# A change to a kernel

A Trainium2 kernel in raw Bass. Each change is traced through the code before it is run; then its result is given, and at the end why.

## The inputs

From the reference program:

~~~python
D_MODEL = 1024
BATCH = 1
SEQ = 512
DEPTH = 2
HEAD_DIM = 64
BLOCK = 128
DIFF_HEADS = 6
DIFF_QK_DIM = HEAD_DIM // 2
DIFF_V_DIM = HEAD_DIM
DIFF_WIDTH = DIFF_HEADS * DIFF_V_DIM
GMLP_GROUPS = 4
GMLP_GROUP_DIM = 64
GMLP_WIDTH = GMLP_GROUPS * GMLP_GROUP_DIM
CHUNK = 128
SWA_HEADS = 6
SWA_KV_HEADS = 2
SWA_GROUP = SWA_HEADS // SWA_KV_HEADS
SWA_WIDTH = SWA_HEADS * HEAD_DIM
WINDOW = 128
MIX_WIDTH = DIFF_WIDTH + GMLP_WIDTH + SWA_WIDTH
IN_SIZES = (DIFF_HEADS * 2 * DIFF_QK_DIM, DIFF_HEADS * 2 * DIFF_QK_DIM, DIFF_WIDTH,
            GMLP_WIDTH, GMLP_WIDTH,
            SWA_WIDTH, SWA_KV_HEADS * HEAD_DIM, SWA_KV_HEADS * HEAD_DIM)
IN_WIDTH = 384 + 384 + 384 + 256 + 256 + 384 + 128 + 128
D_FF = ((-(-8 * D_MODEL // 3) + 255) // 256) * 256
PLE_DIM = 256
N_ATTN_HEADS = DIFF_HEADS + SWA_HEADS
ALIBI_MAX_EXP = 8.0
EPS = 1e-6
NEG_INF = -1e30
RET_HEADS = 4
RET_DK = 128
RET_DV = 128
RET_CHUNK = 128
RET_THETA = 10000.0
DIL_HEADS = 8
DIL_DH = 64
def setup_inputs(seed=0):
    out = dict(first_inputs(seed))
    for name, value in second_inputs(seed + 1).items():
        if name != "x":
            out[name + "_2"] = value
    return out
def setup_inputs(seed=0):
    import zlib
    import numpy as np
    out = dict(_drawn_inputs(seed))
    spreads = {}
    factors = {'lam_q2': 6.723,
     'gmlp_ln_b': 4.587,
     'swa_sinks': 5.18,
     'g_ple_gate': 3.877,
     'ffn_pre_norm_2': 4.539,
     'gla_b_a_2': 5.654,
     'ffn_post_norm_2': 4.741}
    for name, (base, spread) in spreads.items():
        noise = np.random.default_rng([zlib.crc32(name.encode()), seed]).standard_normal(out[name].shape)
        drawn = base * np.exp(spread * noise) if base else spread * noise
        out[name] = __import__('jax').numpy.asarray(drawn.astype(out[name].dtype))
    for name, factor in factors.items():
        out[name] = (out[name] * factor).astype(out[name].dtype)
    return out
~~~

## The kernel

This version passes the check below. Parts that the changes do not touch are left out, as marked.

~~~python
import math
from contextlib import ExitStack
import numpy as np
import concourse.bass as bass
from concourse import mybir
F32 = mybir.dt.float32
F32R = mybir.dt.float32r
I32 = mybir.dt.int32
ACT = mybir.ActivationFunctionType
ALU = mybir.AluOpType
AX = mybir.AxisListType
P = 128
D = 1024
S = 512
KT = D // P
TB = S // P
# ... lines 17 to 22 left out
PLAIN, PAIRS_ST = 10, 17
BLOCK = UNIT // 2
A11, A12, S1, S3, S2, S4, A22 = range(7)
B11, T1, T2, B21, B22, T3, T4 = range(7)
# ... lines 27 to 40 left out
HALF = (slice(0, S // 2), slice(S // 2, S))
# ... lines 42 to 50 left out
def linears():
    out = []
    for l in range(LAYERS):
        out += [(f"a_in{l}", 18, 18, 16 if l else 8), (f"a_out{l}", 8, 0, 9), (f"a_ffn_in{l}", PLAIN, PLAIN + PAIRS_ST, 16),
                (f"a_ffn_out{l}", FT, 0, FT), (f"a_ple_up{l}", 2, 0, 0), (f"a_gate{l}", 8, 11, 8)]
    for l in range(LAYERS):
        n, cat = ((28, 8), (25, 8))[l]
        out += [(f"b_pre_in{l}", PLAIN, PLAIN + PAIRS_ST, 8 if l else 16), (f"b_pre_out{l}", FT, 0, FT),
                (f"b_mix_in{l}", n, n, 8), (f"b_mix_out{l}", 8, 0, cat),
                (f"b_post_in{l}", PLAIN, PLAIN + PAIRS_ST, 8), (f"b_post_out{l}", FT, 0, FT)]
# ... lines 61 to 89 left out
def program(nc, x_in, p_in, weights, cols_in, gmlp_in, dist_in, ident_in, rotary_in,
# ... lines 91 to 93 left out
    with ExitStack() as ctx:
# ... lines 95 to 103 left out
        x = sb("x", [P, KT, S])
        mvh = sb("mvh", [P, KT, S], F32R)
        mvl = sb("mvl", [P, KT, S], F32R)
        big, big_r = sb_shared("big", [P, 28, S], F32R, F32)
        y, y_r = sb_shared("y", [P, KT, S], F32R, F32)
# ... lines 109 to 112 left out
        scr, scr_r = sb_shared("scr", [P, 10, S], F32R, F32)
# ... lines 114 to 116 left out
        rstd_b = sb("rstd_b", [P, S])
        diag = sb("diag", [P, TB, P])
        small = sb("small", [P, 400])
        g1, u1, s1 = scr[:, 0:2, :], scr[:, 2:4, :], scr[:, 4:6, :]
        sq = scr[:, 6:10, :]
        scaled, expo = y[:, 0:4, :], y[:, 4:8, :]
        comb, ptile, onorm = scr[:, 0:2, :], scr[:, 2:4, :], scr[:, 4:6, :]
        def diff_probs(e):
            return big[:, 20 + 4 * e:24 + 4 * e, :]
        def window_probs(e):
            return scr[:, 3:10:3, :] if e else scr[:, 0:3, :]
        def diff_squares(t):
            return scr[:, 6, :] if t < 2 else big[:, 21, :]
# ... lines 130 to 132 left out
        gtmp = scr[:, 7:9, :]
        swapped, dil_out, ret_normal, ret_gated = scr[:, 0:2, :], scr[:, 4:8, :], scr[:, 0:2, :], scr[:, 8:10, :]
# ... lines 135 to 161 left out
        bank_free = sem("bank_free")
# ... lines 163 to 171 left out
        silu_done, hidden_ready = sem("silu_done"), sem("hidden_ready")
# ... lines 173 to 206 left out
        st_sum, st_hi, st_lo = sem("st_sum"), sem("st_hi"), sem("st_lo")
        st_prod, st_copy, st_u = sem("st_prod"), sem("st_copy"), sem("st_u")
# ... lines 209 to 238 left out
        def gla_normal(h):
            return scr[:, (0, 2, 8, 4)[h]:(0, 2, 8, 4)[h] + 2, :].rearrange("p a c -> p (a c)")
# ... lines 241 to 262 left out
        FIRST = [sum(a + b for a, b in WORK[:n]) for n in range(len(WORK) + 1)]
        UNIT_SLOT, UNIT_EARLY = {}, {}
        for s in range(9, 18):
            last = 8 * (s - 8) - 1
            UNIT_SLOT[s] = max(n for n in range(SLOTS) if FIRST[n] <= last and sum(WORK[n]))
# ... lines 268 to 281 left out
        OUT_TILES = ((0, "d0"), (1, "d1"), (3, "g0"), (4, "g1"), (2, "d2"))
        A_ORDER = ["d0", "d1", "w0", "g0", "g1", "w1", "d2", "w2", "w3"]
# ... lines 284 to 306 left out
        PT_ACT = [sum(pt_by_act(q) for q in range(p + 1)) for p in range(PAIRS)]
# ... lines 308 to 328 left out
        B_FIRST = [sum(a + b for a, b in B_WORK[:n]) for n in range(len(B_WORK) + 1)]
# ... lines 330 to 371 left out
        for n in NORM:
            if n in SPLIT_POST:
                parts = [(k, None) for k in range(SPLIT_FROM)] + [(k, h) for h in (0, 1) for k in range(SPLIT_FROM, KT)]
            elif n in SPLIT_PRE or n == "final":
# ... lines 376 to 383 left out
        def part(half):
            return slice(0, S) if half is None else HALF[half]
# ... lines 386 to 392 left out
        def summed_by_pe(name, half):
            if (name, half) == ("final", 1):
                return 3
            return KT - DIRECT.get(name, KT)
# ... lines 397 to 413 left out
        FFN = {n: FT * i for i, n in enumerate(("a_ffn_in0", "a_ffn_in1", "b_pre_in0", "b_post_in0", "b_pre_in1",
# ... lines 415 to 417 left out
        class Pairs:
            def __init__(self, name):
                L, i = lin[name], ffn_no(name)
                self.u0, self.e0, self.i = L.u0, L.e0, i
                self.f0 = FFN[name] + PLAIN // 2
                self.g0 = L.e0 + PLAIN
                self.sum0, self.hi0, self.lo0 = 4 * PAIRS_ST * i, (7 * PAIRS_ST + 4) * i, (7 * PAIRS_ST + 4) * i
                self.prod0, self.copy0, self.u_0 = (7 * PAIRS_ST + 3) * i, 3 * PAIRS_ST * i, PAIRS_ST * i
                self.slot0 = L.u0 + PLAIN
                self.form0 = 7 * i
                self.loads0 = (16 * ((PAIRS_ST + 1) // 2) * i, 16 * (PAIRS_ST // 2) * i)
                m = 4 if name[0] == "a" else 0
                wide = lambda t: t.rearrange("p a (b c) -> p (a b) c", c=S // 2)
                late = [wide(t[:, m + j:m + j + 2, :]) for t in (mvh, mvl) for j in (0, 2)]
                def homes(y, big, scr):
                    ys = [wide(y[:, 2 * j:2 * j + 2, :]) for j in range(1, 4)]
                    tail = [wide(big[:, FT + 2 * j:FT + 2 * j + 2, :]) for j in range(3)]
                    return {B11: ys[0], T3: ys[1], T1: ys[2], B21: tail[0], B22: tail[1], T2: tail[2],
                            T4: wide(scr[:, 6:8, :])}
                self.full, self.low = homes(y, big, scr), homes(y_r, big_r, scr_r)
                tabs = [tab_r[:, 1024 * j:1024 * (j + 1)].rearrange("p (a c) -> p a c", c=S // 2) for j in range(2)]
                pair = lambda t: t.rearrange("p (s a) (b c) -> p s (a b) c", s=2, c=S // 2)
                self.normal = [pair(y[:, 2:6, :]), pair(big[:, FT:FT + 4, :])]
                self.high = {B11: wide(scr_r[:, 8:10, :]), T1: tabs[0], T2: tabs[1]}
                self.high.update(zip((B21, B22, T3, T4), late))
            def block(self, of, form, n=1):
                at = (2 * (self.slot0 % RING) + form) % 8
                return of[:, at // 2:(at + n + 1) // 2, :].rearrange("p a b -> p (a b)")[
                    :, at % 2 * BLOCK:at % 2 * BLOCK + n * BLOCK]
            def hi(self, form, n=1):
                return self.block(w_hi, form, n)
            def lo(self, form, n=1):
                return self.block(w_lo, form, n)
            def sum(self, form, n=1):
                return self.block(w_sum, form, n)
            def raw(self, p, row, half):
                return w_raw[:, (self.slot0 + 2 * (p % 2) + row) % RING, half * BLOCK:(half + 1) * BLOCK]
            def chain_bank(self, p):
                return banks[4 if p % 2 else 6]
            def side_bank(self, p):
                return banks[5 if p % 2 else 7]
        def pair_loop(eng, first, last, body):
            with eng.Fori(0, (last - first) // 2) as t:
                for j in range(2):
                    body(t, first + j)
# ... lines 463 to 469 stand in the diff
        Z_AT = {(4, 1): (0, 1), (5, 0): (2, 3)}
        EXP_AT, LN_AT, LOG_AT = (5, 0), (6, 0), (6, 0)
        SUM_AT = {(7 + h, 0): h for h in range(GLA_H)}
        KEY_AT = {(8 + h, 1): h for h in range(GLA_H)}
        GV_AT = {(10 + i, 0): i for i in range(8)}
        KV_AT = {(12 + 2 * h, 1): (h, 0) for h in range(GLA_H)}
        KV_AT.update({(13 + 2 * h, 0): (h, 1) for h in range(GLA_H)})
        O_AT = {(13 + 2 * h, 1): (h, 0) for h in range(GLA_H)}
        O_AT.update({(14 + 2 * h, 0): (h, 1) for h in range(GLA_H)})
        STATS_AT = {(14 + 2 * h, 1): h for h in range(GLA_H)}
        NORM_AT = {(15 + 2 * h, 0): h for h in range(GLA_H)}
        TURN_AT = {(18, 1): 0, (20, 1): 1, (22, 1): 2, (24, 0): 3}
        GATED0 = 2 * LAYERS + RET_H
        block = ctx.enter_context(nc.Block())
        @block.sync
        def _(sp):
            def load(u, slot):
                return sp.dma_start(w_raw[:, slot, :], weights[bass.ds(u, 1), :, :].rearrange("u p n -> p (u n)"))
            sp.dma_start(cols[:, :], cols_in).then_inc(cols_loaded, 16)
            for u in range(RING):
                load(u, u).then_inc(w_loaded[u], 16)
                for k in ((0,), (1,), (2, 3), (4, 5, 6, 7))[u]:
                    sp.dma_start(x[:, k, :], x_in[:, k, :]).then_inc(x_loaded[k], 16)
            sp.dma_start(ident[:, :], ident_in).then_inc(consts, 16)
            def plain(c0, c1, w0, after=None):
                for c in range(c0, min(c0 + RING, c1)) if after else ():
                    p = PAIRS_ST - 1 - (PAIRS_ST - 1 - (c - c0) // 2) % 2
                    if (c - c0) % 2:
                        sp.wait_ge(st_lo, after.lo0 + 7 * (p + 1) + 2)
                    else:
                        sp.wait_ge(st_sum, after.sum0 + 4 * (p + 1))
                    load(w0 + c, c % RING).then_inc(w_loaded[c % RING], 16)
                c0 += RING if after else 0
                turns = (c1 - c0) // RING
                if turns:
                    with sp.Fori(0, turns) as t:
                        for j in range(RING):
                            sp.wait_ge(w_lo_ready, t * RING + c0 - RING + j + 1)
                            load(t * RING + w0 + c0 + j, (c0 + j) % RING).then_inc(w_loaded[(c0 + j) % RING], 16)
                for c in range(c0 + turns * RING, c1):
                    sp.wait_ge(w_lo_ready, c - RING + 1)
                    load(w0 + c, c % RING).then_inc(w_loaded[c % RING], 16)
            def pairs(name):
                L, st = lin[name], Pairs(name)
                def load_row(t, p, row):
                    slot = (st.slot0 + 2 * (p % 2) + row) % RING
                    load(t * 4 + L.w0 + PLAIN + 2 * p + row, slot).then_inc(st_loaded[p % 2][row], 16)
                for p in range(2):
                    sp.wait_ge(w_lo_ready, L.u0 + PLAIN - RING + 2 * p + 2)
                    load_row(0, p, 0)
                    load_row(0, p, 1)
                def body(t, p):
                    if p == 2:
                        sp.wait_ge(st_lo, st.lo0 + 5)
# ... lines 524 to 530 stand in the diff
                pair_loop(sp, 4, PAIRS_ST, body)
            c0, after = RING, None
            for name in [n for n in lin if in_pairs(n)]:
                L = lin[name]
                before = Pairs(after) if after else None
                plain(c0, L.u0 + PLAIN, L.w0 - L.u0, before)
                pairs(name)
                c0, after = L.u0 + PLAIN, name
            plain(c0, UNITS, lin[after].w0 - lin[after].u0 + 2 * FT - PLAIN, Pairs(after))
            for half in range(2):
                for k in range(0, KT, 2):
                    sp.wait_ge(y_ready, KT * half + k + 2)
                    sp.dma_start(y_out[:, k:k + 2, HALF[half]], y[:, k:k + 2, HALF[half]]).then_inc(out_stored, 16)
            sp.wait_ge(out_stored, 16 * KT)
        @block.gpsimd
        def _(pool):
            def split(u, slot, pieces=1):
                pool.wait_ge(w_hi_ready, u + 1)
                for i in range(pieces):
                    at = slice(i * UNIT // pieces, (i + 1) * UNIT // pieces)
                    last = nc.gpsimd.tensor_tensor(w_lo[:, slot, at], w_raw[:, slot, at],
                                                   w_hi[:, slot, at].bitcast(F32), ALU.subtract)
                last.then_inc(w_lo_ready, 1)
            def split_by_dve(n):
                pool.wait_ge(lo_by_dve, n)
                nc.gpsimd.memset(small[:, 312 + n % 8:313 + n % 8], 0.0).then_inc(w_lo_ready, 1)
                done[0] += 1
            def split_in_pieces():
                split(done[0], done[0] % RING, 2)
                done[0] += 1
            done = [0]
            def splits(until):
                u0 = done[0]
# ... lines 564 to 739 left out
        def _(act):
# ... lines 741 to 748 left out
            def square(name, i, src):
                if name in SPLIT_POST:
                    ge(act, sq_used, USED[name] + min(i - 3, RING))
                elif name == "final":
                    if i % KT >= RING:
                        act.wait_ge(sq_used, used(name, i - 3))
                elif name not in SPLIT_PRE:
                    ge(act, sq_used, USED[name] + i - 3)
                elif i % KT >= RING:
# ... lines 758 to 766 left out
            def moving_from_x(name, gain):
                L = lin[name]
                gate = name.startswith("a_gate")
                after_ffn = DOWN_BEFORE.get(name)
# ... lines 771 to 848 left out
                    square(name, k, x[:, k, :])
                for k in range(KT - 1):
                    after_unit(out, 0, k)
                    squared(k)
                act.wait_ge(mixed_free, l + 1)
                for k in range(RING):
                    moved(k)
                after_unit(out, 0, KT - 1)
                for k in range(RING, KT):
                    moved(k)
                squared(KT - 1)
            def ffn_in(name):
                L, st = lin[name], Pairs(name)
                def silu(s):
                    act.wait_ge(bank_free, L.e0 + s + 1)
                    ring = (s // 2) % 2
                    nc.scalar.activation(s1[:, ring, :], g1[:, ring, :], ACT.Silu).then_inc(silu_done, 1)
                def form_high(form):
                    order = (B11, T1, T2, T3, B22, B21, T4)
                    act.wait_ge(form_sum, st.form0 + order.index(form) + 1)
                    nc.scalar.activation(st.high[form], st.full[form], ACT.Copy).then_inc(form_hi, 1)
                def high(form, src, more=1):
                    nc.scalar.activation(st.hi(form), src, ACT.Copy).then_inc(st_hi, more)
                def raw_high(t, p, form, row, half, more=1):
                    act.wait_ge(st_loaded[p % 2][row], t * 16 + st.loads0[p % 2] + 16 * (p // 2 + 1))
                    high(form, st.raw(p, row, half), more)
                def sum_high(t, q, form, more=1):
                    act.wait_ge(st_sum, t * 8 + st.sum0 + 4 * q + (S1, S2, S4, S3).index(form) + 1)
                    high(form, st.sum(form), more)
                def product_done(t, p, n):
                    act.wait_ge(st_prod, t * 14 + st.prod0 + 7 * p + n)
                def fifth_copy(t, p):
                    product_done(t, p, 2)
# ... lines 882 to 890 stand in the diff
                    nc.scalar.activation(mvh[:, hidden_slot(name) + i, :], big[:, i, :], ACT.Copy).then_inc(mv_hi, 1)
# ... lines 892 to 903 stand in the diff
                        form_high(T4)
                    else:
                        sum_high(t, p, S3)
                    if q < PAIRS_ST:
                        raw_high(t, q, A11, 0, 0)
                    if p:
# ... lines 910 to 922 stand in the diff
                        sum_high(t, q, S2)
                        product_done(t, p, 5)
                        raw_high(t, q, A12, 0, 1)
# ... lines 926 to 936 stand in the diff
                        down_cast(1)
                def first_high(form, n, more=1):
                    act.wait_ge(st_sum, st.sum0 + n)
                    high(form, st.sum(form), more)
                for s in range(PLAIN - RING):
                    after_unit(L, 0, s)
                    if s % 2 == 0:
                        silu(s)
                    if s == 4:
                        form_high(B11)
                    if s == 5:
                        form_high(T1)
                        form_high(T2)
                act.wait_ge(unit_done, L.u0 + PLAIN - 3)
                raw_high(0, 0, A11, 0, 0, 2)
                silu(PLAIN - 4)
                act.wait_ge(unit_done, L.u0 + PLAIN - 2)
                first_high(S1, 1)
                first_high(S3, 2)
                silu(PLAIN - 2)
                first_high(S2, 3, 2)
                raw_high(0, 0, A12, 0, 1)
                first_high(S4, 4)
                act.wait_ge(unit_done, L.u0 + PLAIN)
                form_high(B21)
                form_high(B22)
                period(0, 0)
                period(0, 1)
                pair_loop(act, 2, PAIRS_ST - 2, period)
                period(0, PAIRS_ST - 2)
                period(0, PAIRS_ST - 1)
            def down_high(in_name, i):
                c, st = lin[in_name].u0 + PLAIN + i, Pairs(in_name)
                act.wait_ge(st_prod, st.prod0 + 7 * (PAIRS_ST - 1) + (5, 7, 7, 10)[i])
                weight_hi(c % RING, 16 * (c // RING + 1))
            def ffn_out(name, in_name, tail=0):
                L, f0, slot0 = lin[name], FFN[in_name], hidden_slot(name)
                def cast(t, s):
                    act.wait_ge(hidden_ready, t * RING + f0 + s + 1)
# ... lines 976 to 1127 left out
            def silus(L, tiles, unit=None):
                act.wait_ge(bank_free, L.e0 + (tiles[-1] if unit is None else unit) + 1)
                for m in tiles:
                    nc.scalar.activation(big[:, m, :], big[:, m, :], ACT.Silu).then_inc(mixer_gates, 1)
            def beside_gla(at):
                for b in Z_AT.get(at, ()):
                    act.wait_ge(z_done, b + 1)
                    chain(nc.scalar.activation(scr[:, 4 + b, :], banks[4 + b][:, :], ACT.Abs))
                for b in range(TB):
                    if at == EXP_AT:
                        chain(nc.scalar.activation(scr[:, 4 + b, :], scr[:, 4 + b, :], ACT.Exp, scale=-1.0))
                    if at == LN_AT:
                        nc.scalar.activation(scr[:, 4 + b, :], scr[:, 4 + b, :], ACT.Ln, bias=1.0).then_inc(z_soft, 1)
# ... lines 1141 to 1283 left out
        def _(dve):
# ... lines 1285 to 1354 left out
            def enter_halves(name, gain, norm, update, beside):
                L = lin[name]
                low_weights(L.u0 + 1)
                def low(k, half):
                    at = part(half)
                    dve.wait_ge(mv_hi, L.m0 + KT * half + k + 1)
                    nc.vector.scalar_tensor_tensor(out=mvl[:, k, at], in0=x[:, k, at], scalar=col(gain, k),
                                                   in1=mvh[:, k, at].bitcast(F32), op0=ALU.mult,
                                                   op1=ALU.subtract).then_inc(mv_lo, 1)
                for half in range(2):
                    spread_ready(norm, half)
                    for k in range(KT + 1):
# ... lines 1367 to 1370 left out
                        if k:
                            low(k - 1, half)
# ... lines 1373 to 1390 left out
            def enter_mixed(l):
                L, gain, mixed = lin[f"b_post_in{l}"], f"b_post{l}", add_mix(l)
                def low(k):
                    dve.wait_ge(mv_hi, L.m0 + k + 1)
                    nc.vector.scalar_tensor_tensor(out=mvl[:, k, :], in0=x[:, k, :], scalar=col(gain, k),
                                                   in1=mvh[:, k, :].bitcast(F32), op0=ALU.mult,
                                                   op1=ALU.subtract).then_inc(mv_lo, 1)
                for k in range(KT - 1):
                    mixed(k)
                low(0)
                low(1)
                mixed(KT - 1)
                for k in range(2, KT):
                    low(k)
            def ffn_in(name):
                L, f0, st = lin[name], FFN[name], Pairs(name)
                def unit(s):
                    ring = (s // 2) % 2
                    dve.wait_ge(unit_done, L.u0 + s + 1)
                    dst = (g1 if s % 2 == 0 else u1)[:, ring, :]
                    nc.vector.tensor_tensor(dst, banks[LIN[s % 4]][:, :], rstd_b[:, :], ALU.mult).then_inc(bank_free, 1)
                    if s % 2:
                        dve.wait_ge(silu_done, f0 + s // 2 + 1)
                        dve.wait_ge(bank_free, L.e0 + s + 1)
                        nc.vector.tensor_tensor(big[:, s // 2, :], s1[:, ring, :], u1[:, ring, :],
                                                ALU.mult).then_inc(hidden_ready, 1)
                def normal(k):
                    out = st.normal[k // 4][:, :, k % 4, :]
                    last = nc.vector.scalar_tensor_tensor(
                        out=out, in0=x[:, k, :].rearrange("p (a c) -> p a c", c=S // 2),
                        scalar=col(name[:-1].replace("a_ffn_in", "a_pre_ffn").replace("_in", "") + name[-1], k),
                        in1=banks[BCAST][:, :].rearrange("p (a c) -> p a c", c=S // 2), op0=ALU.mult, op1=ALU.mult)
# ... lines 1423 to 1427 left out
                def form_low(form):
                    order = (B11, T1, T2, B21, B22, T3, T4)
                    dve.wait_ge(form_hi, st.form0 + order.index(form) + 1)
                    nc.vector.tensor_tensor(st.low[form], st.full[form], st.high[form].bitcast(F32),
                                            ALU.subtract).then_inc(form_lo, 1)
                def low(form, src, more, n=1):
                    nc.vector.tensor_tensor(st.lo(form, n), src, st.hi(form, n).bitcast(F32),
                                            ALU.subtract).then_inc(st_lo, more)
                def high_ready(t, q, n):
                    dve.wait_ge(st_hi, t * 14 + st.hi0 + 7 * q + n)
                def summed(t, q, form, a, b):
                    nc.vector.tensor_tensor(st.sum(form), a, b, ALU.add).then_inc(st_sum, 1)
                def sum_ready(t, q, n):
                    dve.wait_ge(st_sum, t * 8 + st.sum0 + 4 * q + n)
                def product_done(t, p, n):
                    dve.wait_ge(st_prod, t * 14 + st.prod0 + 7 * p + n)
                def first_sum(t, q):
                    dve.wait_ge(st_loaded[q % 2][1], t * 16 + st.loads0[q % 2] + 16 * (q // 2 + 1))
                    summed(t, q, S1, st.raw(q, 1, 0), st.raw(q, 1, 1))
                def second_sum(t, q):
                    sum_ready(t, q, 1)
                    summed(t, q, S2, st.sum(S1), st.raw(q, 0, 0))
                def fourth_sum(t, q):
                    sum_ready(t, q, 2)
                    summed(t, q, S4, st.sum(S2), st.raw(q, 0, 1))
                def third_sum(t, q):
                    summed(t, q, S3, st.raw(q, 0, 0), st.raw(q, 1, 0))
                def hidden(t, p):
                    product_done(t, p + 1, 3)
                    dve.wait_ge(silu_done, t * 2 + st.f0 + p + 1)
                    dve.wait_ge(st_u, t * 2 + st.u_0 + p + 1)
                    dst = big[:, bass.ds(t * 2 + PLAIN // 2 + p, 1), :].rearrange("p a b -> p (a b)")
                    nc.vector.scalar_tensor_tensor(out=dst, in0=st.chain_bank(p)[:, :], scalar=-1.0,
                                                   in1=g1[:, p % 2, :], op0=ALU.mult,
                                                   op1=ALU.mult).then_inc(hidden_ready, 1)
                def down_low(i):
                    dve.wait_ge(mv_hi, lin[name.replace("in", "out")].m0 + i + 1)
                    at = hidden_slot(name) + i
                    nc.vector.tensor_tensor(mvl[:, at, :], big[:, i, :], mvh[:, at, :].bitcast(F32),
                                            ALU.subtract).then_inc(mv_lo, 1)
                def last_half(t, p):
                    product_done(t, p, 7)
                    chained = st.chain_bank(p)
                    nc.vector.tensor_tensor(chained[:, S // 2:S], chained[:, 0:S // 2], fifth[:, p % 2, :],
                                            ALU.add).then_inc(st_u, 1)
# ... lines 1473 to 1478 stand in the diff
                        product_done(t, p, 2)
                        first_sum(t, q)
                    else:
                        down_low(0)
# ... lines 1483 to 1496 stand in the diff
                            high_ready(t, q, 4)
                            low(A22, st.raw(p, 1, 1), 2)
                        high_ready(t, q, 6)
                        low(A12, st.raw(q, 0, 1), 1)
                    else:
                        low(S3, st.sum(S3), 2)
                        down_low(2)
                        down_low(3)
                    if p == 0:
# ... lines 1506 to 1512 stand in the diff
                    if p:
                        last_half(t, p)
                    if more:
                        third_sum(t, q)
                        high_ready(t, q, 7)
                        low(S2, st.sum(S2, 2), 2, 2)
                def tail():
                    for s in range(4):
                        unit(s)
                    for k in range(KT):
                        normal(k)
                        if k == 1:
                            unit(4)
                    full = st.full
                    dve.wait_ge(dve_chain, chain.n)
                    nc.vector.tensor_tensor(full[T1], full[B11], full[T3], ALU.subtract).then_inc(form_sum, 1)
                    unit(5)
                    dve.wait_ge(form_sum, st.form0 + 2)
                    nc.vector.scalar_tensor_tensor(out=full[T2], in0=full[T1], scalar=-1.0, in1=full[B22], op0=ALU.mult,
                                                   op1=ALU.subtract).then_inc(form_sum, 1)
                    nc.vector.tensor_tensor(full[T3], full[B22], full[T3], ALU.subtract).then_inc(form_sum, 3)
                    dve.wait_ge(form_sum, st.form0 + 3)
                    nc.vector.scalar_tensor_tensor(out=full[T4], in0=full[T2], scalar=-1.0, in1=full[B21], op0=ALU.mult,
                                                   op1=ALU.subtract).then_inc(form_sum, 1)
                    unit(6)
                    form_low(B11)
                    form_low(T1)
                    unit(7)
                    high_ready(0, 0, 2)
                    low(A11, st.raw(0, 0, 0), 2)
                    first_sum(0, 0)
                    third_sum(0, 0)
# ... lines 1545 to 1548 left out
                    summed(0, 0, S4, st.sum(S2), st.raw(0, 0, 1))
                    high_ready(0, 0, 4)
                    low(S1, st.sum(S1, 2), 2, 2)
                    unit(8)
                    high_ready(0, 0, 7)
                    low(A12, st.raw(0, 0, 1), 1)
                    high_ready(0, 0, 8)
                    low(S2, st.sum(S2, 2), 2, 2)
                    unit(9)
                    for form in (B21, B22, T3, T4):
# ... lines 1559 to 1561 left out
                    pair_loop(dve, 2, PAIRS_ST - 2, period)
                    period(0, PAIRS_ST - 2)
                    period(0, PAIRS_ST - 1)
                    hidden(0, PAIRS_ST - 1)
# ... lines 1566 to 1601 left out
            def mixer_slot(n):
# ... lines 1603 to 1619 left out
                else:
                    h, jt = r // TB, r % TB
                    w = S - jt * P
# ... lines 1623 to 1627 left out
                    nc.vector.tensor_tensor(y[:, 4 * (h % 2) + jt, 0:w], banks[4 + r % 2][:, 0:w],
                                            tab[:, h * S:h * S + w], ALU.mult).then_inc(ret_decayed, 1)
# ... lines 1630 to 1688 left out
            def attention_slot(l, n):
# ... lines 1690 to 1752 left out
                elif n < len(GROUPS):
# ... lines 1754 to 1856 left out
            def beside_gla(at):
                if at == LOG_AT:
                    for b in range(TB):
                        dve.wait_ge(z_soft, b + 1)
                        nc.vector.scalar_tensor_tensor(out=scr[:, b, :], in0=banks[4 + b][:, :], scalar=0.0,
                                                       in1=scr[:, 4 + b, :], op0=ALU.min,
                                                       op1=ALU.subtract).then_inc(log_a, 1)
                if at in SUM_AT:
# ... lines 1865 to 1867 left out
                    nc.vector.tensor_copy(dec, banks[1][:, GLA_CHUNK - 1:S:GLA_CHUNK])
# ... lines 1869 to 1876 left out
                if at in KEY_AT:
                    h = KEY_AT[at]
                    dve.wait_ge(gsc_done, h + 1)
                    nc.vector.tensor_tensor(scr[:, 4 + h, :].rearrange("p (b c) -> p b c", c=P),
# ... lines 1881 to 2077 left out
        def _(pe):
# ... lines 2079 to 2145 left out
            def halves(norm, product):
                for half in range(2):
                    for i in range(SPLIT_FROM, KT):
                        for k in range(KT):
                            last = product(i, k, half)
# ... lines 2151 to 2248 left out
                        if i == 3:
                            last.then_inc(mv_free, 1)
                    last.then_inc(unit_done, 1)
                    paired_units(name)
                    return
                if beside is None and units is None:
                    rest(L, body, RING)
                    return
                for s in range(RING, units or L.n):
                    if s >= done:
                        body(0, s)
                    if beside is not None:
                        beside(s)
            def paired_units(name):
                L, st = lin[name], Pairs(name)
                def product(t, p, bank, weight, n_hi, n_lo, form, begin, more=1):
                    if p == 0:
                        order = (B11, T1, T2, B21, B22, T3, T4)
                        pe.wait_ge(form_hi, st.form0 + order.index(form) + 1)
                        pe.wait_ge(form_lo, st.form0 + order.index(form) + 1)
                    pe.wait_ge(st_hi, t * 14 + st.hi0 + 7 * p + n_hi)
                    high, low = st.high[form], st.low[form]
                    for k in range(4):
                        w = st.hi(weight)[:, k * P:(k + 1) * P]
                        nc.tensor.matmul(bank, w, high[:, k, :], start=(begin and k == 0), stop=False,
                                         skip_group_check=True)
                        nc.tensor.matmul(bank, w, low[:, k, :], start=False, stop=False, skip_group_check=True)
                    pe.wait_ge(st_lo, t * 14 + st.lo0 + 7 * p + n_lo)
                    for k in range(4):
                        w = st.lo(weight)[:, k * P:(k + 1) * P]
                        last = nc.tensor.matmul(bank, w, high[:, k, :], start=False, stop=(k == 3),
                                                skip_group_check=True)
# ... lines 2281 to 2287 stand in the diff
                def period(t, p):
                    chained, left, right = (st.chain_bank(p)[:, 0:S // 2], st.side_bank(p)[:, 0:S // 2],
                                            st.side_bank(p)[:, S // 2:S])
                    if p == 1:
                        pe.wait_ge(bank_free, st.g0)
# ... lines 2293 to 2300 stand in the diff
                    product(t, p, chained, S2, 5 if p else 6, 7, T2, False)
                    copied(t, p, 2)
# ... lines 2303 to 2309 stand in the diff
                down_first(name.replace("in", "out"), lambda: fourth(0, PAIRS_ST - 1, 3))
            def down_first(name, fourth_last):
                L, st, at = lin[name], Pairs(name.replace("out", "in")), hidden_slot(name)
                slot = L.u0 % RING
                def high(n):
                    w = w_hi[:, slot, n * P:(n + 1) * P]
                    nc.tensor.matmul(banks[BACK[n]][:, :], w, mvh[:, at, :], start=True, stop=False)
                    nc.tensor.matmul(banks[BACK[n]][:, :], w, mvl[:, at, :], start=False, stop=False)
                def low(n):
                    return nc.tensor.matmul(banks[BACK[n]][:, :], w_lo[:, slot, n * P:(n + 1) * P], mvh[:, at, :],
                                            start=False, stop=False)
                pe.wait_ge(w_hi_ready, L.u0 + 1)
                pe.wait_ge(mv_lo, L.m0 + 1)
                high(0)
                high(1)
                pe.wait_ge(w_lo_ready, L.u0 + 1)
                low(0)
                low(1)
                for n in (2, 5):
                    high(n)
                    low(n)
                fourth_last()
                pe.wait_ge(hidden_ready, st.f0 + PAIRS_ST - 1)
                high(3)
                low(3)
                pe.wait_ge(bank_free, L.e0 - 1)
                high(4)
                low(4)
                pe.wait_ge(bank_free, L.e0)
                high(7)
                low(7)
                pe.wait_ge(hidden_ready, st.f0 + PAIRS_ST)
                high(6)
                low(6).then_inc(unit_done, 1)
# ... lines 2344 to 2455 left out
            def mixer_slot(n):
# ... lines 2457 to 2502 left out
                def ret_scores_of():
# ... lines 2504 to 2508 left out
                    nc.tensor.matmul(banks[4 + r % 2][:, 0:S - jt * P], big[:, RK + h, jt * P:(jt + 1) * P],
                                     big[:, RQ + h, jt * P:S], start=True, stop=True).then_inc(ret_scores, 1)
# ... lines 2511 to 2544 left out
                for i, k in B_OUT.get(n, ()):
# ... lines 2546 to 2596 left out
            def attention_slot(l, n):
# ... lines 2598 to 2632 left out
                def products(half):
                    n0 = FIRST[n] + (WORK[n][0] if half else 0)
                    for i in range(n0, n0 + WORK[n][half]):
# ... lines 2636 to 2645 left out
                        elif s == 17:
# ... lines 2647 to 2756 left out
            def attention_tail(l):
# ... lines 2758 to 2765 left out
                def product(i, k, half):
                    if k == 0 and half == 0:
                        pe.wait_ge(w_lo_ready, out.u0 + i + 1)
                    n = i + 3 * half
                    if k == 0 and half:
                        pe.wait_ge(y_scaled, 11 * l + BACK_A.index(BACK_A[n]) + 1)
                    return three(banks[BACK_A[n]], (out.u0 + i) % RING, k, k, k == 0, k == KT - 1, half)
                halves(f"a_out{l}", product)
            def gate_units(l):
                L = lin[f"a_gate{l}"]
                def product(i, k, half):
                    if k == 0 and half == 0:
                        pe.wait_ge(w_lo_ready, L.u0 + i + 1)
                    n = i + 3 * half
                    if k == 0:
                        pe.wait_ge(bank_free, L.e0 + n - 3)
                    return three(banks[LIN[n % 4]], (L.u0 + i) % RING, k, k, k == 0, k == KT - 1, half)
                halves(f"a_ple{l}", product)
# ... lines 2784 to 2802 left out
            def beside_gla(at):
# ... lines 2804 to 2808 left out
                for b in Z_AT.get(at, ()):
                    nc.tensor.matmul(banks[4 + b][:, :], big[0:33, GA, b * P:(b + 1) * P],
                                     tab[0:33, 256:768], start=True, stop=True).then_inc(z_done, 1)
                if at in SUM_AT:
# ... lines 2813 to 2815 left out
                    for b in range(TB):
                        last = nc.tensor.matmul(banks[0][:, b * P:(b + 1) * P],
                                                scr[:, b, h * P:(h + 1) * P], tab[:, 0:128], start=True, stop=True)
# ... lines 2819 to 2855 left out
            def gla_values(h, i):
# ... lines 2857 to 2862 left out
                for b in (2 * i, 2 * i + 1):
                    c0 = b % 2 * GLA_DV
                    last = nc.tensor.matmul(banks[i][:, c0:c0 + GLA_DV], scr[:, 4 + h, b * P:(b + 1) * P],
# ... lines 2866 to 3005 left out
def constants():
# ... lines 3007 to 3010 left out
    rel = np.arange(S)[None] - p
# ... lines 3012 to 3017 left out
    pos = np.arange(S, dtype=np.float32)
# ... lines 3019 to 3021 left out
    a_dil, s_dil = np.zeros((P, S), np.float32), np.zeros((P, 1), np.float32)
# ... lines 3023 to 3035 left out
def kernel(**inputs):
# ... lines 3037 to 3042 left out
    arrays = {
        "x": np.ascontiguousarray(i["x"][0].T.reshape(KT, P, S).transpose(1, 0, 2)),
        "p": np.ascontiguousarray(i["p"][:, 0].transpose(0, 2, 1).reshape(LAYERS, 2, P, S).transpose(0, 2, 1, 3)),
# ... lines 3046 to 3052 left out
    out = nc.dram_tensor("out_y", (P, KT, S), F32, kind="ExternalOutput").ap()
# ... lines 3054 to 3056 left out
    return np.ascontiguousarray(y.transpose(1, 0, 2).reshape(D, S).T)[None]
~~~

## The check

Each version is built for the chip and then run in the instruction-level simulator with its race detector on. The run must end, and the outputs must be finite and agree with the reference within bounds. A version can fail by a data race, a semaphore race, a deadlock, NaN or inf, wrong values, a read of memory that it has not written, or a refusal by the build. The simulator fills memory that was never written with NaN and refuses most reads of bytes that still belong to an earlier tile.

## Change 1, to the kernel above

~~~diff
--- before.py
+++ after.py
@@ -463,7 +463,7 @@
             if (last - first) % 2:
                 body(0, last - 1)
         parted = scr[:, 2:4, :]
-        fifth = scr[:, 4, :].rearrange("p (a c) -> p a c", c=S // 2)
+        fifth = scr[:, 5, :].rearrange("p (a c) -> p a c", c=S // 2)
         DOWN_BEFORE = {"b_mix_in0": "b_pre_out0", "b_mix_in1": "b_pre_out1", "b_pre_in1": "b_post_out0"}
         def hidden_slot(name):
             return 0 if name[0] == "a" else 4
@@ -524,7 +524,7 @@
                     else:
                         sp.wait_ge(st_sum, t * 8 + st.sum0 + 4 * (p - 1))
                     load_row(t, p, 0)
-                    sp.wait_ge(st_lo, t * 14 + st.lo0 + 7 * (p - 1) + (4 if p == 2 else 2))
+                    sp.wait_ge(st_lo, t * 14 + st.lo0 + 7 * (p - 1) + {2: 4, 3: 3}.get(p, 2))
                     load_row(t, p, 1)
                 body(0, 2)
                 body(0, 3)
@@ -882,9 +882,13 @@
                     if p >= 2:
                         act.wait_ge(st_u, t * 2 + st.u_0 + p - 1)
                     nc.scalar.activation(fifth[:, p % 2, :], st.side_bank(p)[:, S // 2:S], ACT.Copy).then_inc(st_copy, 1)
+                def silu_pair(t, p):
+                    act.wait_ge(bank_free, t * 2 + st.g0 + p + 1)
+                    g = g1[:, p % 2, :]
+                    nc.scalar.activation(g, g, ACT.Silu).then_inc(silu_done, 1)
                 def sixth_copy(t, p):
                     product_done(t, p, 4)
-                    nc.scalar.activation(parted[:, p % 2, S // 2:S], st.chain_bank(p)[:, 0:S // 2],
+                    nc.scalar.activation(parted[:, (p + 1) % 2, S // 2:S], st.chain_bank(p)[:, 0:S // 2],
                                          ACT.Copy).then_inc(st_copy, 1)
                 def down_cast(i):
                     act.wait_ge(hidden_ready, FFN[name] + i + 1)
@@ -892,12 +896,17 @@
                 def period(t, p):
                     q = p + 1
                     product_done(t, p, 1)
-                    if p < 2:
+                    if p == 0:
+                        act.wait_ge(hidden_ready, st.f0 - 1)
+                    elif p == 1:
                         act.wait_ge(hidden_ready, st.f0)
                     else:
                         ge(act, bank_free, t * 2 + st.g0 + p - 1)
-                    nc.scalar.activation(parted[:, p % 2, 0:S // 2], st.chain_bank(p)[:, 0:S // 2],
+                    nc.scalar.activation(parted[:, (p + 1) % 2, 0:S // 2], st.chain_bank(p)[:, 0:S // 2],
                                          ACT.Copy).then_inc(st_copy, 1)
+                    if p == 1:
+                        silu_pair(t, 0)
+                        sum_high(t, 1, S4)
                     if p == 0:
                         form_high(T3)
                         fifth_copy(t, p)
@@ -910,13 +919,17 @@
                         fifth_copy(t, p)
                     if p == 0:
                         sixth_copy(t, p)
+                    if p == 1:
+                        product_done(t, p, 3)
+                        raw_high(t, p, A22, 1, 1)
                     if q < PAIRS_ST:
                         sum_high(t, q, S1)
                     else:
                         down_cast(2)
-                    if p:
+                    if p > 1:
                         product_done(t, p, 3)
-                    raw_high(t, p, A22, 1, 1, 1 if q < PAIRS_ST else 3)
+                    if p != 1:
+                        raw_high(t, p, A22, 1, 1, 1 if q < PAIRS_ST else 3)
                     if p:
                         sixth_copy(t, p)
                     if q < PAIRS_ST:
@@ -926,11 +939,10 @@
                     else:
                         down_cast(3)
                         down_high(name, 0)
-                    act.wait_ge(bank_free, t * 2 + st.g0 + p + 1)
-                    g = g1[:, p % 2, :]
-                    nc.scalar.activation(g, g, ACT.Silu).then_inc(silu_done, 1)
-                    if q < PAIRS_ST:
-                        sum_high(t, q, S4)
+                    if p:
+                        silu_pair(t, p)
+                        if q < PAIRS_ST:
+                            sum_high(t, q, S4)
                     if q == PAIRS_ST - 1:
                         act.wait_ge(mv_free, st.i + 1)
                         down_cast(0)
@@ -1473,6 +1485,9 @@
                 def period(t, p):
                     q = p + 1
                     more = q < PAIRS_ST
+                    if p == 1:
+                        high_ready(t, q, 1)
+                        low(S3, st.sum(S3), 1)
                     if more:
                         high_ready(t, q, 2)
                         low(A11, st.raw(q, 0, 0), 1)
@@ -1483,14 +1498,17 @@
                         down_low(1)
                     if p:
                         hidden(t, p - 1)
-                        high_ready(t, q, 4)
+                        high_ready(t, q, 3 if p == 1 else 4)
                         low(A22, st.raw(p, 1, 1), 1 if more else 2)
                     if more:
                         product_done(t, p, 4)
                         second_sum(t, q)
                         sum_ready(t, q, 2)
-                        if p:
+                        if p > 1:
                             low(S1, st.sum(S1, 2), 2, 2)
+                        elif p:
+                            high_ready(t, q, 4)
+                            low(S1, st.sum(S1), 1)
                         else:
                             high_ready(t, q, 3)
                             low(S1, st.sum(S1), 1)
@@ -1506,7 +1524,7 @@
                         last_half(t, p)
                     product_done(t, p, 6)
                     dve.wait_ge(st_copy, t * 6 + st.copy0 + 3 * p + 3)
-                    nc.vector.tensor_tensor(g1[:, p % 2, :], st.side_bank(p)[:, :], parted[:, p % 2, :],
+                    nc.vector.tensor_tensor(g1[:, p % 2, :], st.side_bank(p)[:, :], parted[:, (p + 1) % 2, :],
                                             ALU.add).then_inc(bank_free, 1)
                     if more:
                         fourth_sum(t, q)
@@ -2281,7 +2299,7 @@
                     last.then_inc(st_prod, more)
                 def fourth(t, p, more=1):
                     pe.wait_ge(st_u, t * 2 + st.u_0 + p + 1)
-                    product(t, p + 1 if p else 0, st.chain_bank(p)[:, 0:S // 2], A22, 4 if p else 11, 2 if p else 11, T4,
+                    product(t, p + 1 if p else 0, st.chain_bank(p)[:, 0:S // 2], A22, 4 if p else 11, (2 if p == PAIRS_ST - 1 else 3) if p else 11, T4,
                             False, more)
                 def copied(t, p, n):
                     pe.wait_ge(st_copy, t * 6 + st.copy0 + 3 * p + n)
@@ -2293,8 +2311,8 @@
                     elif p:
                         pe.wait_ge(hidden_ready, t * 2 + st.f0 + p - 1)
                         pe.wait_ge(bank_free, t * 2 + st.g0 + p - 1)
-                    product(t, p, chained, A11, 2, 1, B11, True)
-                    product(t, p, right, S1, 3, 2 if p == 1 else 4, T1, True, 1 if p else 2)
+                    product(t, p, chained, A11, 2, 1 if p < 2 else 2, B11, True)
+                    product(t, p, right, S1, 3 if p < 2 else 4, 2 if p == 1 else 4, T1, True, 1 if p else 2)
                     if p:
                         fourth(t, p - 1)
                     copied(t, p, 1)
@@ -2303,7 +2321,7 @@
                     product(t, p, left, A12, 6 if p else 7, 5, B21, False)
                     product(t, p, right, S4, 7 if p else 8, 7, B22, False)
                     copied(t, p, 3)
-                    product(t, p, chained, S3, 8 if p else 4, 11 if p else 4, T3, False)
+                    product(t, p, chained, S3, 8 if p else 4, (4, 8)[p] if p < 2 else 11, T3, False)
                 for p in range(2):
                     period(0, p)
                 pair_loop(pe, 2, PAIRS_ST, period)
~~~

### Trace

1. Hunks in order.
 - `fifth` moves from scr[4] to scr[5].
 - sync: the row 1 load of p=3 waits st_lo +3 instead of +2.
 - ScalarE: `silu_pair` is factored out. `parted` parity becomes (p+1)%2. Period 0 waits hidden_ready f0-1. The silu of pair 0 and hi of S4(1) move into period 1. In period 1, A22(1) goes before S1(2).
 - VectorE, period 1: a separate low of S3(1) comes first, A22 waits hi 3, and S1 goes alone after hi 4. The g1 add uses the new parity.
 - TensorE: thresholds change for A11, S1, `fourth` and S3.

2. scr addresses. Plain units use g1=scr[0:2], u1=scr[2:4], s1=scr[4:6], with ring=(s//2)%2. Units 6 and 7 use ring 1, and units 8 and 9 use ring 0. Period 0 now writes `parted[:, 1]`=scr[3]=u1[1] and `fifth[:, 0]`, the first half of scr[5]=s1[1]. The last reader of both is the unit 7 product, which is the fourth `hidden_ready` increment. With f0=FFN+5, f0-1=FFN+4 is exactly that count. The old `fifth` in scr[4]=s1[0] would have collided with unit 9, so the move and the weaker wait belong together. Period 1 writes parted[0]=scr[2]=u1[0], read by unit 9, and waits f0. That closes, and fifth[1] is the other half of scr[5], free since unit 7.

3. Parity in later trips. At p=2 the copy goes to parted[1] and waits bank_free g0+1, the add of period 0, which read parted[1]. At p=3, parted[0] waits g0+2, the add of period 1, which read parted[0]. Loop pairs keep the parity, and `sixth_copy` and the add use the same index. `fifth` from p=2 waits st_u p-1, the reader two periods back. T4 sits in scr[6:8] and B11 high in scr[8:10], so neither overlaps. scr[5] use in other phases is partly left out; the final reader `last_half` precedes the last `hidden` on VectorE.

4. st_hi, relative to hi0. The prologue gives A11 2, S1 3, S3 4, S2 6, A12 7, S4 8. Period 0 gives A11(1) 9, S1(1) 10, A22(0) 11, S2(1) 12, A12(1) 13. Period 1 gives S4(1) 14, S3(1) 15, A11(2) 16, A22(1) 17, S1(2) 18, S2(2) 19, A12(2) 20, S4(2) 21. Period 2 goes back to S3 22, A11 23, S1 24, A22 25. TensorE at p=1 asks 9, 10, 11 (`fourth`), 12, 13, 14, 15, all matching. At p=2 it asks A11 16, S1 14+4=18 and `fourth(1)` 18, which covers 17. At p≥3, S1 at +4 also asks A22(p-1), which is needed next anyway. Last period: S3(16) is 120, and A22 with 3 gives 123=7*17+4, so the next base holds.

5. st_lo. The prologue ends at 7. Period 0: A11(1) 8, S1(1) 9, A22(0) 11, A12(1) 12, S2/S4(1) 14. Period 1: S3(1) 15, A11(2) 16, A22(1) 17, S1(2) 18, A12(2) 19, then 21. TensorE: S3(1) asks 7+8=15, A11(2) asks 14+2=16, S1(2) asks 18, `fourth(1)` asks 14+3=17. For p=2..15, `fourth` asks +3 when A22 is +2 and S1/S3 reach +4, and S1 of that period already waited for +4. For p=16 the constant is 2, and A22 increments by 2. At p=0, S3 asks 4 as before. In the loop body p=2 with t>0, `fourth(t, 1)` means pair 2t+1, and +3 is covered by +4.

6. Raw slots. Row 1 of p=3 overwrites row 1 of p=1. Its last reader is VectorE's low A22(1) at 17, and the wait is 7*2+3=17. ScalarE's read precedes it through `high_ready(t, q, 3)`=17. p=2 still asks 11. p=4 asks 23, and A22(2) is 21+2=23. `pair_loop(sp, 4, ...)` never sees key 3.

7. Are single-buffered sums overwritten before S4(1) is read late? `fourth_sum(2)` runs in VectorE's period 1, while period 0 ends with `high_ready(t, q, 7)`=14, which is hi of S4(1). So the read is finished. `third_sum(2)` overwrites S3 after `last_half(1)`'s `product_done(1, 7)`, whose product needed hi 15 and lo 15. `first_sum(2)` follows `product_done(1, 2)`, which needed hi 10 and lo 9.

8. Overwrites of w_hi and w_lo. hi S4(1) follows `product_done(1,1)`, after all TensorE work of pair 0. hi A22(1) follows `product_done(1,3)`, which is `fourth(0)`, and that had waited lo 11. hi S1(2) comes after the same wait, so product S1(1) (count 2) is done. low S3(1): S3(0) ended at prod 7, awaited by `last_half(0)`. low A22(1) follows `hidden(0)` with prod (1,3). low S1(2) follows prod (1,4). low A11(2) has hi 16, which ScalarE issues after prod (1,1).

9. Deadlock around the moved silu. VectorE's period 0 holds at hi 14. ScalarE reaches it after prod (1,1), hidden_ready f0, bank_free g0+1 and the S4(1) sum. TensorE's A11(1) needs bank_free g0, hi 9, lo 8: all available. bank_free g0+1 is the add before `fourth_sum(1)`, itself before the hold. VectorE then releases S2/S4 lows to 14. In ScalarE's period 1, prod (1,3) needs st_u 1 from `last_half(0)` and hi/lo 11, all earlier. S1(2) needs `first_sum(2)`, reached after hi 16 and prod (1,2). `hidden(0)` needs the silu, already issued. hi 17 precedes hi 18, and A12(2) at 20 precedes `silu_pair(1)`, whose bank_free g0+2 needs prod (1,6) and copy 6. TensorE's S4(1) has hi 14 and lo 14. No cycle appears.

10. PSUM. ScalarE's first copy of pair 0 reads bank 6 while TensorE writes bank 7; S2 waits `copied(t, p, 1)`. Pair 1 uses banks 4 and 5. `fourth(0)` writes bank 6 after `last_half(0)`, and ScalarE's period 1 copy reads bank 4. At p=2, bank 6 is rewritten after hidden_ready f0+1 and bank 7 after bank_free g0+1.

11. Did the old f0 wait protect anything else in period 0? form_high T3 and T4 write mvl halves read by plain units, covered by `unit_done` L.u0+PLAIN. In period 0 g1[0] is written only by VectorE's add, after unit 9 in its own order with silu_done awaited. That closes.

12. Weighing: every shifted count agrees with its new threshold. The riskiest new access is ScalarE's early write of scr[3] and scr[5] in period 0, closed by `act.wait_ge(hidden_ready, st.f0 - 1)`. Remaining doubt lies in left-out lines of neighbouring phases. The forecast is a pass.

Verdict before the run: it passes the check (chance of passing: 90 in 100).

### Result

The version passed the check. It also gave the right result on a Trainium2 chip.

## Why change 1 passed

A near version failed with a data race:

~~~text
RaceCondition: Single-core race (core 0)
WRITE(scr) without proper synchronization with prior op READ(scr) which is DVE instruction #456, but this WRITE is only synchronized with DVE instructions through #452.
Prior Instruction I-7833 : DVE TensorTensor wait:S[bank_free]>=32 out=[dt.float32@big_set+2048:[[14336, 128], [1, 512]]] in=[dt.float32@scr_set+2048:[[5120, 128], [1, 512]], dt.float32@scr_set+1024:[[5120, 128], [1, 512]]] op=AluOpType.mult  update:S[hidden_ready]++1
[cut]
~~~

From that version to this one:

~~~diff
--- before.py
+++ after.py
@@ -464,5 +464,5 @@
                 body(0, last - 1)
         parted = scr[:, 2:4, :]
-        fifth = scr[:, 4, :].rearrange("p (a c) -> p a c", c=S // 2)
+        fifth = scr[:, 5, :].rearrange("p (a c) -> p a c", c=S // 2)
         DOWN_BEFORE = {"b_mix_in0": "b_pre_out0", "b_mix_in1": "b_pre_out1", "b_pre_in1": "b_post_out0"}
         def hidden_slot(name):
~~~

The riskiest change is the weaker wait in period 0. `act.wait_ge(hidden_ready, st.f0)` became `st.f0 - 1`, so ScalarE can start period 0 before VectorE's plain unit 9 has multiplied `s1[:, ring, :]` by `u1[:, ring, :]`. Since `self.f0 = FFN[name] + PLAIN // 2` is FFN+5, `f0 - 1` is the fourth product, that of unit 7.

Unit 9 has ring (9//2)%2 = 0 and reads scr[4] and scr[2]; unit 7 has ring 1 and read scr[5] and scr[3]. ScalarE's period 0 may therefore write only ring 1 slots. Its two users were moved there: `parted[:, (p + 1) % 2, ...]` gives scr[3], and `fifth = scr[:, 5, :]` gives half of scr[5]. Period 1 writes scr[2] only after `hidden_ready` reaches `st.f0`. VectorE's `g1` add reads the same parity.

The near version kept `fifth` in scr[4]. Its message names the reader: a multiply with inputs at scr+2048 and scr+1024 and output at big+2048. With 512 elements a slot these are scr[4], scr[2] and big[4], which is unit 9. The cut message does not print the writer, but the only line that differs is the slot of `fifth`, which only `fifth_copy` writes, and period 1's copy comes after the wait for `st.f0`; that leaves period 0's `fifth_copy`. The rule comes from the message: the write must be ordered after that read, and VectorE had been awaited only through #452, not #456.

The trace in hindsight. The forecast was right. Step 2 decided it: it placed units 7 and 9 in their rings and stated that `fifth` in scr[4] would collide with unit 9, which the near version's race bears out.

Step 8 is false in "after all TensorE work of pair 0". `product_done(1,1)` is count 8, while `fourth(0)`, pair 0's A22 product, is count 10. It is harmless: the S4(0) product, the reader of that block, is count 6.

The recounted thresholds of steps 4 to 6 agree with the code: hi 9 to 15 at p=1, lo 15 to 18, and 17 for row 1 of p=3. The passing run settles step 12's doubt about the left-out neighbouring phases for this check, and the chip run gave the right result.

To carry over. When a wait is lowered by one count in a kernel with two-slot rings, work out which ring slot the unawaited unit still reads, and check that every ring buffer written behind the weaker wait alone lies in the other slot, with writer and reader using the same parity.
